# A change to a kernel

A Trainium2 kernel in raw Bass. Each change is traced through the code before it is run; then its result is given, and at the end why.

## The inputs

From the reference program:

~~~python
D_MODEL = 1024
BATCH = 1
SEQ = 256
DEPTH = 2
N_HEADS = 8
N_KV_HEADS = 2
HEAD_DIM = 64
Q_PER_KV = N_HEADS // N_KV_HEADS
ATTN_WIDTH = N_HEADS * HEAD_DIM
KV_WIDTH = N_KV_HEADS * HEAD_DIM
N_BRANCH = 3
CMP_LEN = 32
CMP_STRIDE = 16
CMP_HIDDEN = 128
SEL_LEN = 64
SEL_TOPK = 16
N_LOCAL_SEL = 2
WINDOW = 512
Q_BLOCK = 64
CONV_WIDTH = D_MODEL // 2
CONV_KERNEL = 31
MIX_WIDTH = ATTN_WIDTH + CONV_WIDTH
IN_WIDTH = ATTN_WIDTH + 6 * KV_WIDTH + N_HEADS * N_BRANCH + 2 * CONV_WIDTH
ROPE_THETA = 500000.0
ROPE_DIM = HEAD_DIM // 4
D_FF = 7 * D_MODEL // 2
N_EXPERTS = 8
TOP_K = 2
MOE_BLOCK = 128
EPS = 1e-6
MEM_LEN = 256
MLA_HEADS = 6
MLA_NOPE = 64
MLA_ROPE = 32
MLA_V = 64
MLA_Q_RANK = 256
MLA_KV_RANK = 128
ROPE_THETA_2 = 10000.0
DIFF_HEADS = 6
DIFF_HD = 32
MOBA_HEADS = 4
MOBA_HD = 64
MOBA_BLOCK = 256
MOBA_TOPK = 3
MOBA_Q_CHUNK = 32
Q_BLOCK_2 = 128
CROSS_HEADS = 4
CROSS_HD = D_MODEL // CROSS_HEADS
D_FF_2 = 4 * D_MODEL
NEG = -1e30
N_ALIBI = DIFF_HEADS + MOBA_HEADS
def setup_inputs(seed=0):
    out = dict(first_inputs(seed))
    for name, value in second_inputs(seed + 1).items():
        if name != "x":
            out[name + "_2"] = value
    return out
def setup_inputs(seed=0):
    import zlib
    import numpy as np
    out = dict(_drawn_inputs(seed))
    spreads = {}
    factors = {'q_norm_g': 4.873,
     'k_norm_g': 3.84,
     'cmp_pos_k': 6.464,
     'attn_norm_2': 4.487,
     'mla_q_norm_2': 8.0,
     'mla_kv_norm_2': 8.0,
     'diff_lambda_q1_2': 5.278,
     'diff_lambda_k1_2': 8.0,
     'diff_sub_norm_2': 7.083,
     'cross_norm_2': 8.0,
     'mem_norm_2': 8.0,
     'mlp_norm_2': 2.89,
     'final_norm_2': 2.845}
    for name, (base, spread) in spreads.items():
        noise = np.random.default_rng([zlib.crc32(name.encode()), seed]).standard_normal(out[name].shape)
        drawn = base * np.exp(spread * noise) if base else spread * noise
        out[name] = jnp.asarray(drawn.astype(out[name].dtype))
    for name, factor in factors.items():
        out[name] = (out[name] * factor).astype(out[name].dtype)
    return out
~~~

## The kernel

This version passes the check below. Parts that the changes do not touch are left out, as marked.

~~~python
from contextlib import ExitStack
import numpy as np
import concourse.bass as bass
from concourse import mybir
F32 = mybir.dt.float32
F32R = mybir.dt.float32r
I32 = mybir.dt.int32
U32 = mybir.dt.uint32
ALU = mybir.AluOpType
ACT = mybir.ActivationFunctionType
AX = mybir.AxisListType.X
P = 128
S = 256
T = S // P
D = 1024
KC = D // P
# ... lines 17 to 20 left out
HEADS, KV_HEADS, HD = 8, 2, 64
QPK = HEADS // KV_HEADS
ATTN_W = HEADS * HD
CMP_LEN, CMP_STRIDE, CMP_HID = 32, 16, 128
NCMP = (S - CMP_LEN) // CMP_STRIDE + 1
CONV_CH, TAPS = 512, 31
CC = CONV_CH // P
PE_TAPS = 28
# ... lines 29 to 35 stand in the diff
IN1 = 2328
F1 = 3584
J1 = F1 // 512
EXPERTS = 8
SLOTS = P
MLA_H, NOPE, MROPE, MLA_V, QRANK, KVR = 6, 64, 32, 64, 256, 128
DIFF_H, DIFF_D = 6, 32
MOBA_H = 4
CROSS_H, CROSS_D = 4, 256
# ... lines 45 to 55 left out
HALF = KC // 2
# ... lines 57 to 68 left out
def build(nc, a, out):
    ctx = ExitStack()
    with ctx:
# ... lines 72 to 75 left out
        PS = ctx.enter_context(nc.psum_tensor("PS", [P, 8, BANK], F32))
# ... lines 77 to 79 left out
        X = sb("X", [P, T, D])
        H = sb("H", [P, T, D])
        ht_at = nc.sbuf_base
        HTh = sb("HTh", [P, KC, S], F32R)
        HTl = sb("HTl", [P, KC, S], F32R)
        proj = sb("proj", [P, T, IN2])
# ... lines 86 to 92 left out
        ident = sb("ident", [P, P])
        ones = sb("ones", [P, P])
        mean_w = sb("mean_w", [P, P])
        before = sb("before", [P, P])
# ... lines 97 to 118 left out
        row_rs = sb("row_rs", [P, 2, T])
# ... lines 120 to 128 left out
        kc_sb = sb("kc_sb", [16, 4, HD])
# ... lines 130 to 144 left out
        QT = scr[:, 0:24 * S].rearrange("p (m s) -> p m s", s=S)
        CT = scr[:, 4096:4096 + CC * (S + TAPS - 1)].rearrange("p (c s) -> p c s", c=CC)
        Y = scr[:, 5248:5248 + CC * S].rearrange("p (c s) -> p c s", c=CC)
# ... lines 148 to 150 left out
        CQT = QT[:, 12:15, :]
# ... lines 152 to 161 left out
        sil = projf[:, 0:1024].rearrange("p (t n) -> p t n", t=T)
# ... lines 163 to 180 left out
        w_half = sem("w_half")
        lin_full = sem("lin_full")
        lin_out = sem("lin_out")
# ... lines 184 to 210 left out
        conv_step = sem("conv_step")
        far_taps = sem("far_taps")
        far_full = sem("far_full")
        far_out = sem("far_out")
# ... lines 215 to 230 left out
        router_a = sem("router_a")
# ... lines 232 to 260 left out
        def col1(layer, name, n=1, off=0):
            c = layer * C1W + C1[name] + off
            return cols[:, c:c + n]
        def col2(layer, name, n=1, off=0):
# ... lines 265 to 267 left out
        def raw_slot(r, k, n, rows=P):
            return ring[0:rows, r % RING, 0:k * n].rearrange("p (k n) -> p k n", k=k)
        def split_slot(i, k, n):
# ... lines 271 to 280 stand in the diff
        def heads_of(ap, n):
            return ap.rearrange("p (h d) -> p h d", h=n)
        def places(un):
            return list(range(4))[un["slots"]]
        def pt_order(units, extras, x):
# ... lines 286 to 293 left out
        def tok(t):
            return slice(t * P, t * P + P)
        def nsa_units():
            out_ = []
            for br in (1, 2, 0):
                for j in range(2):
                    for t in range(T):
                        heads = [(g, 2 * j + i) for g in range(KV_HEADS) for i in range(2)]
                        q = [QT[64 * g:64 * g + HD, i, tok(t)] for g, i in heads]
                        if br == 0:
                            kl, kbs, needs = NCMP, [NCMP], 1
                            key = [kcT[64 * g:64 * g + HD, 0:NCMP] for g, _ in heads]
                            val = [[kc_sb[0:NCMP, 2 + g, :]] for g, _ in heads]
                            bias = ("shared", cmask[:, t, 0:NCMP])
                        else:
                            kl, kbs, needs = (t + 1) * P, None, 0
# ... lines 310 to 317 left out
        def mla_units():
            out_ = []
            for b0, n in ((0, 2), (2, 1)):
                for t in range(T):
                    kl = (t + 1) * P
                    sc, val = [], []
                    for a in range(2):
                        for b in range(b0, b0 + n):
                            r = 64 * a
                            sc.append([(QT[r:r + NOPE, 12 + b, tok(t)], QT[r:r + NOPE, 18 + b, 0:kl]),
                                       (QT[r:r + MROPE, 15 + b, tok(t)], QT[r:r + MROPE, 21, 0:kl])])
                            val.append([VV[:, kb, 2 * b + a, :] for kb in range(t + 1)])
                    dst = H[:, t, 0:MLA_H * MLA_V].rearrange("p (b a d) -> p a b d", a=2, b=3)[:, :, b0:b0 + n, :]
                    out_.append(unit(t, kl, sc, ("shared", causal[:, S - kl:]), 96 ** -0.5, val, MLA_V, ("plain",), dst,
                                     needs=7))
            return out_
        def diff_units(layer):
            out_ = []
            for ha, hb in ((0, 2), (1, 3), (4, 5)):
                for t in range(T):
                    kl = (t + 1) * P
                    sc, val, slopes = [], [], []
                    scale = DIFF_D ** -0.5
                    for k in range(2):
                        for h in (ha, hb):
                            r, slot = (64 * (h % 2) + k * DIFF_D, h // 2) if h < 4 else (k * DIFF_D, h - 2)
                            sc.append([(QT[r:r + DIFF_D, slot, tok(t)], QT[r:r + DIFF_D, 4 + slot, 0:kl])])
                            val.append([proj[:, kb, DV0 + h * 64:DV0 + h * 64 + 64] for kb in range(t + 1)])
                            slopes.append(-SLOPES[h] / scale)
                    dst = heads_of(H[:, t, 384:768], DIFF_H)[:, ha:hb + 1:hb - ha, :]
                    out_.append(unit(t, kl, sc, ("slopes", dist[:, t, 0:kl], slopes), scale, val, 64, ("diff", layer), dst))
            return out_
        def moba_units():
            out_ = []
            for t in range(T):
                kl = (t + 1) * P
                sc, val = [], []
                order = [2 * b + a for a in range(2) for b in range(2)]
                for h in order:
                    r = 64 * (h % 2)
                    sc.append([(QT[r:r + 64, 8 + h // 2, tok(t)], QT[r:r + 64, 10 + h // 2, 0:kl])])
                    val.append([proj[:, kb, MV0 + h * 64:MV0 + h * 64 + 64] for kb in range(t + 1)])
# ... lines 360 to 366 stand in the diff
            for g in range(2):
                for t in range(T):
                    hs = (2 * g, 2 * g + 1)
# ... lines 370 to 376 stand in the diff
            for h in range(0, n_heads, 2):
                k = min(2, n_heads - h)
                srcs = [src[:, t, base + (h + i) * width:base + (h + i + 1) * width]
                        for i in range(k) for t in range(T)]
                target = QT if dst is None else dst
                out_.append((srcs, target[0:width, dst0 + h:dst0 + h + k, :], None))
# ... lines 383 to 389 left out
        for v, c0 in enumerate((KCMP0, VCMP0)):
# ... lines 391 to 404 left out
        def chunks_batch(chunks, slot, rows=P):
            return ([c for chunk in chunks for c in chunk], QT[0:rows, slot:slot + len(chunks), :], None)
        def plain_chunk(src, c0, n=P):
# ... lines 408 to 410 left out
        t_diff = []
        for c0, slot in ((DQ0, 0), (DK0, 4)):
            t_diff.append(chunks_batch([plain_chunk(proj, c0), plain_chunk(proj, c0 + P)], slot))
            t_diff.append(chunks_batch([plain_chunk(proj, c0 + 256, 64), plain_chunk(proj, c0 + 320, 64)], slot + 2, 64))
        t_moba = [chunks_batch([plain_chunk(proj, c0 + P * b) for b in range(2)], slot)
                  for c0, slot in ((MQ0, 8), (MK0, 10))]
        qn, kn = ([plain_chunk(src, P * b) for b in range(3)] for src in (proj, H))
        qr = [plain_chunk(QR.rearrange("p t h d -> p t (h d)"), P * b) for b in range(3)]
# ... lines 419 to 425 stand in the diff
        IN1_BLOCKS = [(GLU_A0, 512), (GLU_G0, 512), (0, 512), (512, 512), (1024, 280)]
        IN2_BLOCKS = [(0, 416), (416, 512), (928, 512), (1440, 512), (1952, 384)]
        raw_of, size_of, pe_done = [], [], []
        def plan():
# ... lines 430 to 438 left out
            def linear(widths):
                for n in widths:
                    split(HALF * n)
                    c.lin += T
                    split(HALF * n, (lin_full, c.lin))
# ... lines 444 to 611 left out
        def _(pool):
# ... lines 613 to 625 left out
            def far_tap_matrices(layer, j0, j1):
                for j in range(j0, j1):
                    pool.tensor_scalar(far_matrix(j), ident[:], col1(layer, "cw", 1, FAR * TAPS + j), None,
                                       ALU.mult).then_inc(far_taps, 1)
# ... lines 630 to 645 left out
            pool.affine_select(out=causal[:, P:S], in_=causal[:, P:S], compare_op=ALU.is_ge, fill=MASKED,
                               base=0, pattern=[[-1, P]], channel_multiplier=1).then_inc(const_ok, 1)
            for t in range(T):
                pool.affine_select(out=cmask[:, t, :], in_=cmask[:, t, :], compare_op=ALU.is_ge, fill=MASKED,
                                   base=t * P - (CMP_LEN - 1), pattern=[[-CMP_STRIDE, 16]],
                                   channel_multiplier=1).then_inc(const_ok, 1)
            pool.affine_select(out=cvalid[:, 0:1], in_=cvalid[:, 0:1], compare_op=ALU.is_ge, fill=0.0,
                               base=-(CMP_LEN - 1), pattern=[[0, 1]], channel_multiplier=1).then_inc(const_ok, 1)
            pool.wait_ge(const_ok, 1)
            pool.wait_ge(cols_ld, 16)
            pool.iota(slot_no[:], pattern=[[1, P]], base=0, channel_multiplier=0,
                      allow_small_or_imprecise_dtypes=True).then_inc(const_ok, 1)
            for layer in range(LAYERS):
                row_power(0)
# ... lines 660 to 672 stand in the diff
                row_power(0)
                power(4, 12)
                row_power(1, 0, 0)
# ... lines 676 to 678 left out
        def _(pe):
            c = Count()
            turned_at = {}
            def piece():
                c.piece += 1
                c.raw += 1
                pe.wait_ge(w_lo, c.piece)
                return c.piece - 1
            def plain(k, n, rows=P):
# ... lines 688 to 690 left out
            def product(out_, hi, lo, w, wcol, start, stop):
                high, low = (part[wcol] for part in w)
                pe.matmul(out_, hi, high, start=start, stop=False)
                pe.matmul(out_, hi, low, start=False, stop=False)
                return pe.matmul(out_, lo, high, start=False, stop=stop)
            def lin_bank():
                if c.lin >= 4:
                    pe.wait_ge(lin_out, c.lin - 3)
                c.lin += 1
                return 4 + (c.lin - 1) % 4
            def linear(n, late=None, mid=None, after_tile=None, halves=(0, 1), ready=None):
                banks = [lin_bank() for _ in range(T)]
                for step, half in enumerate(halves):
                    if step == 1 and late:
                        late()
                    w = split_slot(piece(), HALF, n)
                    for t in range(T):
                        normed(half, t)
                        for i in range(HALF):
                            kc = half * HALF + i
                            if ready and i % 2 == 0:
                                ready(kc // 2, step, t)
                            mm = product(PS[:, banks[t], 0:n], HTh[:, kc, tok(t)], HTl[:, kc, tok(t)], w,
                                         (slice(None), i), (step, i) == (0, 0), (step, i) == (1, HALF - 1))
                        if step == 1:
                            mm.then_inc(lin_full, 1)
                        if (step, t) == (0, 0) and after_tile:
                            after_tile()
                    if step == 0:
                        mm.then_inc(w_half, 1)
                        if mid:
                            mid()
# ... lines 723 to 740 left out
            def linear_plain(lhs, k, n_all, n):
                w = plain(k, n_all)
                for c0 in range(0, n_all, n):
                    for t in range(T):
                        bank = lin_bank()
                        for kc in range(k):
                            mm = pe.matmul(PS[:, bank, 0:n], lhs(kc, t), w[:, kc, c0:c0 + n],
                                           start=(kc == 0), stop=(kc == k - 1))
                        mm.then_inc(lin_full, 1)
            def turn(batches):
                for srcs, dst, gain in batches:
                    if c.turn >= 4:
                        pe.wait_ge(turn_out, c.turn - 3)
                    off = 0
                    for s in srcs:
                        rows, width = s.shape[0], s.shape[1]
                        mm = pe.transpose(PS[0:width, c.turn % 4, off:off + rows], s, ident[0:rows, 0:rows])
                        off += rows
                    mm.then_inc(turned, 1)
                    c.turn += 1
# ... lines 761 to 786 left out
            def added(n):
                pe.wait_ge(lin_out, n)
# ... lines 789 to 795 left out
            def rows(n=1):
                c.misc += n
                pe.wait_ge(rows_ready, c.misc)
            def attention(units, extras={}, tail=None, amid={}):
# ... lines 800 to 819 left out
                def probs(i, before_turns=None):
# ... lines 821 to 831 left out
                    for x, (srcs, dst, _) in zip(extra[before_x:], extras.get(i, ())):
# ... lines 833 to 835 left out
                        for k, s in enumerate(srcs):
                            rows, width = s.shape[0], s.shape[1]
                            mm = pe.transpose(PS[0:width, 4 + x % 2, k * P:k * P + rows], s, ident[0:rows, 0:rows])
                        mm.then_inc(pt_full, 1)
                def values(i):
                    u, un = u0 + i, units[i]
                    pe.wait_ge(pt_out, first[i] + len(un["kbs"]))
# ... lines 843 to 846 left out
                    dv = un["dv"]
                    for m, vs in enumerate(un["values"]):
                        for kb, v in enumerate(vs):
                            mm = pe.matmul(PS[:, o_bank(un, u), m * dv:(m + 1) * dv],
                                           PT[0:un["kbs"][kb], u % 2, kb, m, :], v,
                                           start=(kb == 0), stop=(kb == len(vs) - 1))
                    mm.then_inc(o_full, 1)
# ... lines 854 to 861 stand in the diff
                        if (i, 0) in amid:
                            amid[i, 0]()
                        if i <= n:
                            probs(i - 1, before_turns)
                        if (i, 1) in amid:
                            amid[i, 1]()
                        if i == n and tail:
                            tail[1](u0 + tail[0])
                        if i >= 2:
                            values(i - 2)
                        if (i, 2) in amid:
                            amid[i, 2]()
                    if not tail:
                        pe.wait_ge(o_out, u0 + n)
                return begin, finish
            def ffn(chunks, gated, after_tile, turns):
                parts = 2 if gated else 1
                def hidden(j):
                    for g in range(parts):
                        for half in range(2):
                            w = split_slot(piece(), HALF, 512)
                            for t in range(T):
# ... lines 884 to 889 left out
                                for i in range(HALF):
                                    kc = half * HALF + i
# ... lines 892 to 897 left out
                            if not (g == parts - 1 and half == 1):
                                mm.then_inc(w_half, 1)
# ... lines 900 to 950 left out
                def unread(n):
                    for k in range(n):
                        pe.matmul(PS[:, 2 * (k % 2), :], HTh[:, k % HALF, tok(k % T)],
                                  HTh[:, 0:2, :].rearrange("p k s -> p (k s)"), start=True, stop=True)
# ... lines 955 to 1076 left out
            for layer in range(LAYERS):
# ... lines 1078 to 1093 left out
                mm.then_inc(lin_full, 1)
                for v in range(2):
# ... lines 1096 to 1101 left out
                    mm.then_inc(lin_full, 1)
                rows()
                turn(t_nsa)
                kc_bank = lin_bank()
                pe.wait_ge(lin_out, c.lin - 1)
                for v in range(2):
                    mm = pe.transpose(PS[:, kc_bank, 256 + 30 * v:286 + 30 * v], t_hid[v], ident[0:2 * NCMP, 0:2 * NCMP])
# ... lines 1109 to 1118 stand in the diff
                    lin_bank()
                    pe.wait_ge(conv_step, (layer + 1) * len(CONV_OPS))
                    pe.wait_ge(far_out, layer + 1)
                    for k in range(CC):
                        mm = pe.matmul(ln_mean, mean_w[:], Y[:, k, :], start=(k == 0), stop=(k == CC - 1))
                    mm.then_inc(lin_full, 1)
                def channel_var():
# ... lines 1126 to 1131 left out
                    mm.then_inc(lin_full, 1)
                def channel_scale():
# ... lines 1134 to 1136 left out
                    mm.then_inc(lin_full, 1)
                amid = {(i, 1): (lambda i=i: far_taps_of(i)) for i in range(1, 9)}
# ... lines 1139 to 1141 left out
                begin, finish = attention(nsa_units(), nsa_extras, (10, lambda n: turn_after(n, t_mix1[0:1])),
# ... lines 1143 to 1150 left out
                mm.then_inc(lin_full, 1)
# ... lines 1152 to 1156 left out
                for step, ks in enumerate(MIX1_ORDER):
                    for t in range(T):
                        if banks[t] == 6:
                            pe.wait_ge(lin_out, ln_done)
                        elif banks[t] == 7:
                            pe.wait_ge(o_out, c.unit)
# ... lines 1163 to 1168 left out
                mm.then_inc(w_half, 1)
                pe.wait_ge(mixT_ok, layer + 1)
                w = split_slot(piece(), HALF, 512)
                for t in range(T):
# ... lines 1173 to 1175 left out
                    mm.then_inc(lin_full, 1)
# ... lines 1177 to 1182 left out
            for layer in range(LAYERS):
                base = c.lin
                if layer == 0:
                    for half in range(2):
                        turn_half(X, half)
                    linear(IN2_BLOCKS[0][1])
                else:
                    linear_by_tile(IN2_BLOCKS[0][1], last_tile)
                linear(IN2_BLOCKS[1][1])
                rows()
                turn(t_latent(layer))
# ... lines 1194 to 1203 stand in the diff
                u0 = c.unit
                def unread(i):
                    pe.wait_ge(sm_ready, u0 + i)
                    bank = 2 * ((u0 + i + 1) % 2)
# ... lines 1208 to 1218 stand in the diff
                x0 = c.lin
                linear(512, after_tile=lambda: turn_half(MEM, 1))
                linear(512)
                linear(512, mid=lambda: (added(x0 + 4), turn(t_cross_k[0:2])))
                linear(512, after_tile=lambda: turn(t_cross_k[2:4]),
                       mid=lambda: (added(x0), pe.wait_ge(turn_out, c.turn), turn_half(X, 0)))
                linear(512, after_tile=lambda: turn_half(X, 1))
                q0 = c.lin
                begin, finish = attention(cross_units(), cross_extras,
# ... lines 1228 to 1236 left out
        def _(act):
            c = Count()
            past_moe = [False]
            def ahead():
                limit = len(raw_of) if past_moe[0] else before_moe
                while c.split < min(c.piece + AHEAD, limit):
# ... lines 1243 to 1248 left out
                    act.activation(Wh[:, i % SPLITS, 0:n], ring[:, r % RING, 0:n], ACT.Copy).then_inc(w_hi, 1)
# ... lines 1250 to 1269 left out
            def turn_mix(batches):
                for srcs, dst, gain in batches:
                    act.wait_ge(turned, c.turn + 1)
                    act.activation(dst, PS[:, c.turn % 4, :].rearrange("p (m s) -> p m s", m=2),
                                   ACT.Copy).then_inc(mix_hi, 1)
                    c.turn += 1
            def take(dst, func=ACT.Copy, n=None, rows=P, more=None, scale=1.0):
                c.lin += 1
                act.wait_ge(lin_full, c.lin)
                bank = 4 + (c.lin - 1) % 4
                width = n or dst.shape[-1]
                if more:
                    d2, f2, o2 = more
                    act.activation(dst, PS[0:rows, bank, 0:width], func, scale=scale)
                    return act.activation(d2, PS[0:rows, bank, o2:o2 + d2.shape[-1]], f2, scale=scale).then_inc(lin_out, 1)
                return act.activation(dst, PS[0:rows, bank, 0:width], func, scale=scale).then_inc(lin_out, 1)
            def turn(batches):
                for srcs, dst, gain in batches:
                    act.wait_ge(turned, c.turn + 1)
                    width = dst.shape[0]
                    n = dst.shape[1] * dst.shape[2]
                    src = PS[0:width, c.turn % 4, 0:n].rearrange("p (m s) -> p m s", m=dst.shape[1])
                    if gain is None:
                        act.activation(dst, src, ACT.Copy).then_inc(turn_out, 1)
# ... lines 1294 to 1300 stand in the diff
                def exps(i):
                    u, un = u0 + i, units[i]
                    act.wait_ge(sm_ready, u + 1)
                    if u >= 4:
                        act.wait_ge(o_out, u - 3)
                    for m in range(len(un["scores"])):
                        row = SM[:, u % 2, m, 0:un["kl"]]
                        ins = act.activation(row, row, ACT.Exp, bias=nb[:, u % 2, m:m + 1], scale=un["scale"],
                                             accum_out=sums[:, u % 4, m:m + 1])
                    ins.then_inc(p_ready, 1)
                def copies(i):
                    u, un = u0 + i, units[i]
                    k = len(un["scores"])
                    for kb, size in enumerate(un["kbs"]):
                        x = first[i] + kb
                        act.wait_ge(pt_full, x + 1)
                        if u >= 2:
                            act.wait_ge(o_full, u - 1)
                        act.activation(PT[0:size, u % 2, kb, 0:k, :],
                                       PS[0:size, 4 + x % 2, 0:k * P].rearrange("p (m s) -> p m s", m=k),
                                       ACT.Copy).then_inc(pt_out, 1)
                    before_x = sum(len(extras.get(k, ())) for k in range(i))
                    for x, (srcs, dst, _) in zip(extra[before_x:], extras.get(i, ())):
                        act.wait_ge(pt_full, x + 1)
                        cols_ = sum(s.shape[0] for s in srcs)
                        act.activation(dst, PS[0:dst.shape[0], 4 + x % 2, 0:cols_].rearrange(
                            "p (m s) -> p m s", m=dst.shape[1]), ACT.Copy).then_inc(pt_out, 1)
# ... lines 1328 to 1333 stand in the diff
                        meanwhile[i]()
                    if i == 1:
                        copies(0)
            def ffn(chunks, gated, gains=None):
                parts = 2 if gated else 1
                p0 = c.piece
                for j in range(chunks):
# ... lines 1341 to 1344 left out
                    for t in range(T):
# ... lines 1346 to 1350 left out
                        act.activation(sil[:, t, :], PS[:, bank, :], ACT.Silu if gated else ACT.Relu,
                                       scale=row_rs[:, 0, t:t + 1]).then_inc(hid_act, 1)
                    c.piece += at_turn(j, chunks)
                    ahead()
                    for t in range(T):
                        act.wait_ge(hid_tr, c.hid + 2 * j + t + 1)
                        bank = 2 * t + 1 if gated else 2 * t + j % 2
                        act.activation(hTh[:, j % 2, :, tok(t)], PS[:, bank, :].rearrange("p (k s) -> p k s", k=4),
                                       ACT.Copy).then_inc(hid_hi, 1)
# ... lines 1360 to 1368 left out
            def first_high():
                base, raw = before_moe, raw_of[before_moe - 1] + 1
                for i in range(PRIMED):
                    act.wait_ge(*pe_done[base + i - SPLITS])
                    act.wait_ge(e_ld[(raw + i) % RING], 16)
                    act.activation(Wh[:, (base + i) % SPLITS, :], ring[:, (raw + i) % RING, :],
                                   ACT.Copy).then_inc(e_hi, 1)
            def moe(gains):
                base, raw = before_moe, raw_of[before_moe - 1] + 1
                act.wait_ge(lin_out, c.lin)
                for bank in (4, 5):
                    ins = act.activation(PS[:, bank, :], dist[:].rearrange("p t s -> p (t s)"), ACT.Copy, scale=0.0)
                ins.then_inc(e_down, 2)
                take(logits_T, rows=2 * EXPERTS)
                c.lin += 1
                row_scale()
                for t in range(T):
# ... lines 1386 to 1391 stand in the diff
                    for h in range(2):
                        act.wait_ge(e_gath, first + h)
                        for i in range(HALF):
                            k = h * HALF + i
                            ins = act.activation(xgh[:, k, :], PS[:, 6 + h, i * P:i * P + P], ACT.Copy,
                                                 scale=gains[:, k:k + 1])
                        ins.then_inc(e_xh, 1)
                def output(i):
                    act.wait_ge(e_down, i * J1 + 2)
                    for half in range(2):
                        act.activation(yeh[:, half * 512:half * 512 + 512], PS[:, 4 + half, :],
                                       ACT.Copy).then_inc(e_y, 1)
                def turn_of_expert(it, more):
                    at = [PRIMED]
                    def split_to(n):
                        while at[0] < n:
# ... lines 1408 to 1417 left out
                            act.activation(Wh[:, (base + i) % SPLITS, :], ring[:, (raw + i) % RING, :],
                                           ACT.Copy).then_inc(e_hi, 1)
                            at[0] += 1
                    def silu(j):
# ... lines 1422 to 1424 left out
                        act.activation(sil[:, j % 2, :], PS[:, 2 * (j % 2), :], ACT.Silu).then_inc(e_act, 1)
                    def high_turned(j):
                        act.wait_ge(e_tr, it * J1 + (j + 1))
                        act.activation(hmh[:], PS[:, 2 * (j % 2), :].rearrange("p (k s) -> p k s", k=4),
                                       ACT.Copy).then_inc(e_th, 1)
# ... lines 1430 to 1432 left out
                    for j in range(1, J1):
                        split_to(6 * j + AHEAD)
                        high_turned(j - 1)
                        if j == 1:
                            act.wait_ge(e_dt, it + 1)
                            act.activation(dispT[:].rearrange("p t s -> p (t s)"), PS[:, 6, 0:2 * P],
                                           ACT.Copy).then_inc(e_dts, 1)
# ... lines 1440 to 1448 left out
                high_rows(1)
                with act.Fori(0, last) as it:
# ... lines 1451 to 1460 stand in the diff
                if layer == 0:
                    act.wait_ge(cols_ld, 16)
                    norm(col1(layer, "attn", 8), BY_HALF[0:2])
                    ahead()
                    norm(col1(layer, "attn", 8), BY_HALF[2:4])
                for k, (c0, n) in enumerate(IN1_BLOCKS):
# ... lines 1467 to 1472 left out
                    for t in range(T):
                        rs_t = row_rs[:, 0, t:t + 1]
                        if k == 2:
                            c.lin += 1
                            act.wait_ge(lin_full, c.lin)
                            act.activation(proj[:, t, 0:ATTN_W].rearrange("p (q g d) -> p g q d", g=KV_HEADS, q=QPK),
                                           PS[:, 4 + (c.lin - 1) % 4, :].rearrange("p (g q d) -> p g q d", g=KV_HEADS, q=QPK),
                                           ACT.Copy, scale=rs_t).then_inc(lin_out, 1)
                        elif k < 2:
                            take(proj[:, t, c0:c0 + n], ACT.Sigmoid if k == 1 else ACT.Copy, scale=rs_t)
                        elif k == 3:
                            c.lin += 1
                            act.wait_ge(lin_full, c.lin)
                            src = PS[:, 4 + (c.lin - 1) % 4, :]
                            act.activation(proj[:, t, KCMP0:KCMP0 + 256], src[:, 0:256], ACT.Copy, scale=rs_t)
                            act.activation(two_heads(t, KSLC0), src[:, 256:512].rearrange("p (a b) -> p a b", a=2),
                                           ACT.Copy, scale=rs_t).then_inc(lin_out, 1)
                        else:
                            c.lin += 1
                            act.wait_ge(lin_full, c.lin)
# ... lines 1493 to 1495 left out
                            act.activation(proj[:, t, GATE0:GATE0 + 24], src[:, 256:280], ACT.Sigmoid,
                                           scale=rs_t).then_inc(lin_out, 1)
# ... lines 1498 to 1506 left out
                    if k < 4:
                        for j in range(k * PE_TAPS // 4, (k + 1) * PE_TAPS // 4):
                            ins = act.activation(tap_matrix(j), ident[:], ACT.Copy,
                                                 scale=col1(layer, "cw", 1, (CC - 1) * TAPS + j))
                        ins.then_inc(taps_ready, 1)
                c.lin += 1
                act.wait_ge(lin_full, c.lin)
                act.activation(Y[:, CC - 1, :], PS[:, 4 + (c.lin - 1) % 4, 0:S], ACT.Identity,
                               bias=col1(layer, "cb", 1, CC - 1)).then_inc(lin_out, 1)
                for v in range(2):
                    take(hid_rows_sb[:, v, :], ACT.Gelu_apprx_tanh, rows=2 * NCMP)
                turn(t_nsa)
                act.wait_ge(turned, c.turn + 1)
# ... lines 1520 to 1527 stand in the diff
                for k in range(CC):
                    if k == 2:
                        turn_mix(t_mix1[1:2])
                    act.activation(Y[:, k, :], Y[:, k, :], ACT.Silu, bias=col1(layer, "lnb", 1, k),
                                   scale=col1(layer, "lng", 1, k)).then_inc(mixT_hi, 1)
# ... lines 1533 to 1541 left out
            for layer in range(LAYERS):
                if layer == 0:
                    ahead()
                    norm(col2(layer, "attn", 8), BY_HALF)
                def take_block(k):
# ... lines 1547 to 1552 stand in the diff
                            c.lin += 1
                            act.wait_ge(lin_full, c.lin)
                            src = PS[:, 4 + (c.lin - 1) % 4, 0:3 * width].rearrange("p (h d) -> p h d", h=3)
# ... lines 1556 to 1560 left out
                            ins.then_inc(lin_out, 1)
                def another():
                    c.piece += 1
                    ahead()
                for k in range(4):
# ... lines 1566 to 1568 left out
                        row_scale()
                    take_block(k)
                    if k == 1:
# ... lines 1572 to 1583 stand in the diff
                ahead()
                add_out(col2(layer, "mem", 8))
                for n in range(4):
# ... lines 1587 to 1619 left out
        def _(dve):
# ... lines 1621 to 1715 left out
            def rotate_apart(q, cos, sin):
                r = [rt[:, i, 0:MLA_H * 16].rearrange("p (n h) -> p n h", n=MLA_H) for i in range(4)]
                x1, x2 = q[:, 0:MLA_H, 0:16], q[:, 0:MLA_H, 16:32]
                cb, sb_ = (v.unsqueeze(1).to_broadcast([P, MLA_H, 16]) for v in (cos, sin))
# ... lines 1720 to 1741 left out
                    last.then_inc(signal, 1)
            def conv_ops(layer, k0, k1):
                for k in range(k0, k1):
# ... lines 1745 to 1751 stand in the diff
                    if (j, ch) != (PE_TAPS, CC - 1):
                        dve.wait_ge(conv_step, layer * len(CONV_OPS) + CONV_OPS.index((j - 1, ch)) + 1)
                    dve.scalar_tensor_tensor(out=Y[:, ch, :], in0=src, scalar=w, in1=Y[:, ch, :],
                                             op0=ALU.mult, op1=ALU.add).then_inc(conv_step, 1)
            def attention(units, extras={}, between=None):
                u0, count = c.unit, len(units)
                first, _, c.pt = pt_order(units, extras, c.pt)
                c.unit += count
                def mask(i):
                    u, un = u0 + i, units[i]
                    n, kl = len(un["scores"]), un["kl"]
                    dve.wait_ge(sc_full, u + 1)
                    if i >= 2:
                        dve.wait_ge(pt_full, first[i - 2] + len(units[i - 2]["kbs"]))
# ... lines 1766 to 1771 left out
                            ins = dve.tensor_tensor_reduce(tile[:, m, :], raw[:, m, :], un["bias"][1], 1.0, -3e38,
                                                           ALU.add, ALU.max, mx[:, u % 2, m:m + 1])
# ... lines 1774 to 1776 left out
                            ins = dve.scalar_tensor_tensor(out=tile[:, m, :], in0=un["bias"][1], scalar=s,
                                                           in1=raw[:, m, :], op0=ALU.mult, op1=ALU.add)
# ... lines 1779 to 1781 left out
                    dve.tensor_scalar(nb[:, u % 2, 0:n], mx[:, u % 2, 0:n], -un["scale"], None,
                                      ALU.mult).then_inc(sm_ready, 1)
# ... lines 1784 to 2089 left out
            for layer in range(LAYERS):
# ... lines 2091 to 2174 left out
                def between(i, n):
                    if i == 1:
                        dve.wait_ge(lin_out, base + 14)
                        sq = norm_tmp[0:NCMP, 0:2 * HD].rearrange("p (h d) -> p h d", d=HD)
                        seq(dve.tensor_tensor(sq, kk, kk, ALU.mult))
                        seq(dve.tensor_reduce(st[0:NCMP, 0:2], sq, AX, ALU.add))
                        eps_in(2, HD)
                    elif i == 3:
                        power()
# ... lines 2184 to 2189 stand in the diff
                        dve.wait_ge(lin_out, c.lin)
                        dve.tensor_tensor(SQ, Y, Y, ALU.mult).then_inc(ln_sq, 1)
                    elif i == 11:
                        bank_of()
                        dve.tensor_scalar(st[:, 0:T], ln_var, EPS, None, ALU.add).then_inc(pow_in, 1)
                    elif i == 12:
                        power()
                        for t in range(T):
                            dve.tensor_scalar(diag[:, t, :], ident[:], rs[:, t:t + 1], None, ALU.mult).then_inc(
                                (lin_out, ln_diag)[t], 1)
                    elif i == 13:
                        turn_mix(t_mix1_lo[0:1], t_mix1[0:1])
                        bank_of()
                        scale = ln_mean.unsqueeze(1).to_broadcast([P, CC, S])
                        dve.tensor_tensor(Y, Y, scale, ALU.mult).then_inc(lin_out, 1)
# ... lines 2205 to 2208 left out
                for k in range(CC):
# ... lines 2210 to 2212 left out
                    dve.wait_ge(mixT_hi, layer * CC + k + 1)
# ... lines 2214 to 2222 left out
            for layer in range(LAYERS):
# ... lines 2224 to 2232 left out
                base = c.lin
# ... lines 2234 to 2237 left out
                dve.wait_ge(lin_out, base + 2)
# ... lines 2239 to 2251 left out
                dve.wait_ge(lin_out, base + 10)
                for t in range(T):
                    sin, cos = sin_cos(24 + 16 * t, 16)
# ... lines 2255 to 2264 stand in the diff
                        for t in range(T):
                            view = H[:, t, 384:768]
                            seq(dve.tensor_tensor(norm_tmp[:], view, view, ALU.mult))
# ... lines 2268 to 2338 left out
    rows = []
# ... lines 2340 to 2359 left out
~~~

## The check

Each version is built for the chip and then run in the instruction-level simulator with its race detector on. The run must end, and the outputs must be finite and agree with the reference within bounds. A version can fail by a data race, a semaphore race, a deadlock, NaN or inf, wrong values, a read of memory that it has not written, or a refusal by the build. The simulator fills memory that was never written with NaN and refuses most reads of bytes that still belong to an earlier tile. The race detector takes semaphore waits and drains, with what follows from them, as order. Queue order serves between TensorE's matmuls and transposes, except in the row-tile case below; on another engine it does not order a compute instruction's write after an earlier compute instruction's read, whatever the distance. It also counts as data races, when nothing orders them, two engines on one PSUM bank and 32-partition quadrant, reads included; two matmuls from different row tiles of one tiling mode into one bank and quadrant; and two Pool instructions in which different Q7 cores both read or both write the same 16 partitions, the cores being counted from each operand's start partition. A wait on an engine's compute instruction covers its earlier compute instructions. Most reads of SBUF or PSUM bytes last written under another tensor's name are refused, padding included.

## Change 1, to the kernel above

~~~diff
--- before.py
+++ after.py
@@ -29,7 +29,8 @@
 UNREAD = 3
 LIN1 = 21
 FAR = CC - 2
-CONV_OPS = [(j, ch) for j in range(TAPS) for ch in range(FAR)] + [(j, CC - 1) for j in range(PE_TAPS, TAPS)]
+FAR_TAPS = 20
+CONV_OPS = [(j, ch) for j in range(TAPS) for ch in range(FAR + (j >= FAR_TAPS))] + [(j, CC - 1) for j in range(PE_TAPS, TAPS)]
 Q0, KCMP0, VCMP0, KSLC0, VSLC0, KWIN0, VWIN0, GATE0, GLU_A0, GLU_G0 = (
     0, 768, 896, 512, 1024, 640, 1152, 1280, 1304, 1816)
 NORMED = HEADS + 2 * KV_HEADS
@@ -271,10 +272,10 @@
             return [w[:, i % SPLITS, 0:k * n].rearrange("p (k n) -> p k n", k=k) for w in (Wh, Wl)]
         def bc4(ap, n):
             return ap.unsqueeze(2).to_broadcast([ap.shape[0], ap.shape[1], n])
-        def unit(t, kl, scores, bias, scale, values, dv, end, dst, kbs=None, needs=0):
+        def unit(t, kl, scores, bias, scale, values, dv, end, dst, kbs=None, needs=0, one=True):
             n = len(scores)
             apart = 2 if n == 2 and dv < P else 1
-            return dict(t=t, kl=kl, one=end[0] == "nsa", scores=scores, bias=bias, scale=scale, values=values, dv=dv, end=end, dst=dst,
+            return dict(t=t, kl=kl, one=one, scores=scores, bias=bias, scale=scale, values=values, dv=dv, end=end, dst=dst,
                         kbs=kbs or [P] * (kl // P), needs=needs, slots=slice(0, n * apart, apart))
         def o_bank(un, u):
             return 7 if un["one"] else 6 + u % 2
@@ -360,7 +361,7 @@
                 scale = 64 ** -0.5
                 bias = ("slopes", dist[:, t, 0:kl], [-SLOPES[DIFF_H + h] / scale for h in order])
                 dst = H[:, t, 768:1024].rearrange("p (b a d) -> p a b d", a=2, b=2)
-                out_.append(unit(t, kl, sc, bias, scale, val, 64, ("plain",), dst, needs=2))
+                out_.append(unit(t, kl, sc, bias, scale, val, 64, ("plain",), dst, needs=4))
             return out_
         def cross_units():
             out_ = []
@@ -370,7 +371,7 @@
                     sc = [[(CQT8[:, 2 * h + c, tok(t)], CKT8[:, 2 * h + c, :]) for c in range(2)] for h in hs]
                     val = [[proj[:, kb, D + h * CROSS_D:D + (h + 1) * CROSS_D] for kb in range(2)] for h in hs]
                     dst = heads_of(H[:, t, 2 * g * CROSS_D:2 * (g + 1) * CROSS_D], 2)
-                    out_.append(unit(t, S, sc, None, CROSS_D ** -0.5, val, CROSS_D, ("plain",), dst, needs=2 * g))
+                    out_.append(unit(t, S, sc, None, CROSS_D ** -0.5, val, CROSS_D, ("plain",), dst, needs=2 * g, one=False))
             return out_
         def heads_batch(src, base, width, n_heads, dst0, dst=None):
             out_ = []
@@ -419,7 +420,7 @@
         kr = [plain_chunk(H, 768)]
         mla_chunks = qn + qr + kn + kr
         t_mla = [chunks_batch(mla_chunks[k:k + 2], 12 + k) for k in range(0, 10, 2)]
-        mix_extras = {i: [b] for i, b in enumerate(t_moba + t_mla)}
+        mix_extras = {0: t_moba[0:1], 2: t_mla[0:1], 3: t_mla[1:2], 4: t_moba[1:2], 5: t_mla[2:4], 6: t_mla[4:5]}
         def t_latent(layer):
             return [([proj[:, t, k * P:k * P + P] for t in range(T)], CQT[:, k:k + 1, :],
                      col2(layer, "qn", 1, k) if k < 2 else col2(layer, "kvn")) for k in range(3)]
@@ -660,13 +661,14 @@
                 pool.wait_ge(lin_full, layer * LIN1 + 10)
                 far_tap_matrices(layer, 0, 6)
                 power(24)
-                far_tap_matrices(layer, 6, TAPS)
+                far_tap_matrices(layer, 6, FAR_TAPS)
                 power(2, T)
                 row_power(0)
             pool.memset(dispT[:].bitcast(F32), 0.0).then_inc(zeroed, 1)
             second, raw = before_moe + 1, raw_of[before_moe - 1] + 2
             pool.wait_ge(e_hi, PRIMED)
             pool.wait_ge(e_lo, 1)
+            pool.wait_ge(router_a, 2)
             pool.tensor_tensor(Wl[:, second % SPLITS, :], ring[:, raw % RING, :], Wh[:, second % SPLITS, :].bitcast(F32),
                                ALU.subtract).then_inc(e_lo, 1)
             for layer in range(LAYERS):
@@ -854,8 +856,8 @@
                 def begin():
                     for i in range(2):
                         scores(i)
-                def finish(before_turns=None):
-                    pe.wait_ge(lin_out, c.lin)
+                def finish(before_turns=None, drained=None):
+                    pe.wait_ge(lin_out, drained or c.lin)
                     for i in range(1, n + 2):
                         if 2 <= i < n:
                             scores(i)
@@ -1109,10 +1111,10 @@
                 mm.then_inc(turned, 1)
                 c.turn += 1
                 def far_taps_of(i):
-                    for j in range((i - 1) * TAPS // 8, i * TAPS // 8):
-                        pe.wait_ge(far_taps, layer * TAPS + j + 1)
+                    for j in range((i - 1) * FAR_TAPS // 8, i * FAR_TAPS // 8):
+                        pe.wait_ge(far_taps, layer * FAR_TAPS + j + 1)
                         mm = pe.matmul(PS[:, 6, 0:S], far_matrix(j), CT[:, FAR, j:j + S], start=(j == 0),
-                                       stop=(j == TAPS - 1))
+                                       stop=(j == FAR_TAPS - 1))
                     if i == 8:
                         mm.then_inc(far_full, 1)
                 def channel_mean():
@@ -1194,10 +1196,7 @@
                 linear(IN2_BLOCKS[2][1])
                 pe.wait_ge(turn_out, c.turn)
                 linear_plain(lambda kc, t: CQT[:, kc, tok(t)], 2, 576, 288)
-                linear(IN2_BLOCKS[3][1])
-                linear_plain(lambda kc, t: CQT[:, 2, tok(t)], 1, 768, 384)
-                pe.wait_ge(lin_out, base + 6)
-                turn(t_diff)
+                linear(IN2_BLOCKS[3][1], mid=lambda: (added(base + 6), turn(t_diff)))
                 def mixed(n):
                     rows()
                     turn_after(n, t_mixed[0:2])
@@ -1208,11 +1207,34 @@
                     for k in range(UNREAD):
                         pe.matmul(PS[:, bank + k % 2, :], HTh[:, k % CC, tok(k % T)], HTh[:, 0:2, :].rearrange("p k s -> p (k s)"),
                                   start=True, stop=True)
-                begin, finish = attention(diff_units(layer) + moba_units() + mla_units(), mix_extras, (8, mixed),
-                                          {(i, 0): (lambda i=i: unread(i)) for i in range(1, 12)})
-                linear(IN2_BLOCKS[4][1], mid=begin)
-                rows()
-                finish()
+                late = []
+                bank_6 = base + 16 - (base + 1) % 4
+                def last_block(t, half):
+                    n = IN2_BLOCKS[4][1]
+                    if t == 0:
+                        late.append(split_slot(piece(), HALF, n))
+                    if half == 0:
+                        added((bank_6, base + 17)[t])
+                        c.lin += 1
+                    for i in range(HALF):
+                        kc = half * HALF + i
+                        mm = product(PS[:, 6, 0:n], HTh[:, kc, tok(t)], HTl[:, kc, tok(t)], late[half], (slice(None), i),
+                                     kc == 0, kc == KC - 1)
+                    if half == 1:
+                        mm.then_inc(lin_full, 1)
+                    elif t == 1:
+                        mm.then_inc(w_half, 1)
+                amid = {(i, 0): (lambda i=i: unread(i)) for i in range(6, 12)}
+                for i in range(2 * T):
+                    amid[i + 1, 0] = lambda i=i: last_block(i // 2, i % 2)
+                first_block = amid[1, 0]
+                amid[1, 0] = lambda: (first_block(), added(base + 16))
+                amid[2, 2] = rows
+                amid[5, 0] = lambda: (added(base + 18), unread(5))
+                begin, finish = attention(diff_units(layer) + moba_units() + mla_units(), mix_extras, (8, mixed), amid)
+                begin()
+                linear_plain(lambda kc, t: CQT[:, 2, tok(t)], 1, 768, 384)
+                finish(drained=bank_6)
                 turn_after(c.unit - 2, t_mixed[2:3])
                 mixed_linear(MIX_ORDER, c.unit)
                 linear(512, mid=lambda: (pe.wait_ge(mem_ld, 16 * (layer + 1)), turn_half(MEM, 0)))
@@ -1294,7 +1316,7 @@
                     else:
                         act.activation(dst, src, ACT.Copy, scale=gain).then_inc(turn_out, 1)
                     c.turn += 1
-            def attention(units, extras={}, meanwhile={}):
+            def attention(units, extras={}, meanwhile={}, ahead_of={}):
                 u0, n = c.unit, len(units)
                 first, extra, c.pt = pt_order(units, extras, c.pt)
                 c.unit += n
@@ -1328,6 +1350,8 @@
                 for i in range(n + 1):
                     if i >= 2:
                         copies(i - 1)
+                    if i in ahead_of:
+                        ahead_of[i]()
                     if i < n:
                         exps(i)
                     if i in meanwhile:
@@ -1386,6 +1410,7 @@
                     act.activation(H[:, t, :], X[:, t, :], ACT.Copy, scale=row_rs[:, 0, t:t + 1]).then_inc(h_rows, 1)
                 act.wait_ge(gate_in, 1)
                 act.activation(rt8[:, 8, 0:T], rt8[:, 7, 0:T], ACT.Exp).then_inc(gate_ok, 1)
+                act.activation(sil[:, 0, 0:8], ident[:, 0:8], ACT.Silu)
                 act.wait_ge(routed, 1)
                 last = act.value_load(nit[0:1, 1:2], min_val=EXPERTS - 1, max_val=2 * EXPERTS - 1)
                 def high_rows(first):
@@ -1451,10 +1476,6 @@
                     turn_of_expert(it, True)
                 turn_of_expert(last, False)
                 output(last + 1)
-            def take_far(layer):
-                act.wait_ge(far_full, layer + 1)
-                act.activation(Y[:, FAR, :], PS[:, 6, 0:S], ACT.Identity,
-                               bias=col1(layer, "cb", 1, FAR)).then_inc(far_out, 1)
             def two_heads(t, c0):
                 return proj[:, t, c0:c0 + 2 * (VSLC0 - KSLC0)].rearrange("p (a b) -> p a b", a=2)[:, :, 0:KV_HEADS * HD]
             for layer in range(LAYERS):
@@ -1520,8 +1541,7 @@
                 act.activation(hid[:].rearrange("p v n -> p (v n)"), PS[:, 4 + c.lin % 4, 256:316], ACT.Copy).then_inc(turn_out, 1)
                 c.turn += 1
                 attention(nsa_units(), nsa_extras,
-                          {0: lambda: take(kc_sb[0:NCMP, :, :].rearrange("p a b -> p (a b)"), rows=NCMP),
-                           8: lambda: take_far(layer)})
+                          {0: lambda: take(kc_sb[0:NCMP, :, :].rearrange("p a b -> p (a b)"), rows=NCMP)})
                 c.lin += 3
                 turn_mix(t_mix1[0:1])
                 act.wait_ge(lin_out, c.lin)
@@ -1547,6 +1567,12 @@
                     c0, n = IN2_BLOCKS[k]
                     for t in range(T):
                         take(proj[:, t, c0:c0 + n], scale=row_rs[:, 0, t:t + 1])
+                def take_last(t):
+                    c0, n = IN2_BLOCKS[4]
+                    c.lin += 1
+                    act.wait_ge(lin_full, c.lin)
+                    act.activation(proj[:, t, c0:c0 + n], PS[:, 6, 0:n], ACT.Copy,
+                                   scale=row_rs[:, 0, t:t + 1]).then_inc(lin_out, 1)
                 def take_heads(parts, width):
                     for half in range(2):
                         for t in range(T):
@@ -1572,12 +1598,11 @@
                         turn(t_latent(layer))
                     elif k == 2:
                         take_heads((QN, QR), NOPE + MROPE)
+                        turn(t_diff)
                     elif k == 3:
                         take_heads((KN, VV), NOPE + MLA_V)
-                turn(t_diff)
-                another()
                 attention(diff_units(layer) + moba_units() + mla_units(), mix_extras,
-                          {0: lambda: (another(), take_block(4))})
+                          {0: another, 4: another}, {2: lambda: take_last(0), 4: lambda: take_last(1)})
                 turn_mix(t_mixed)
                 c.lin += 4
                 c.piece += 2
@@ -1745,7 +1770,7 @@
                     j, ch = CONV_OPS[k]
                     src = CT[:, ch, j:j + S]
                     w = col1(layer, "cw", 1, ch * TAPS + j)
-                    if j == 0:
+                    if (j, ch) in ((0, 0), (0, 1), (FAR_TAPS, FAR)):
                         dve.tensor_scalar(Y[:, ch, :], src, w, col1(layer, "cb", 1, ch), ALU.mult,
                                           ALU.add).then_inc(conv_step, 1)
                         continue
@@ -2184,6 +2209,10 @@
                         heads_norm(kk, 0, 2, HD, bc[0:NCMP, layer * B1W + HD:layer * B1W + 2 * HD], 0)
                         sin, cos = sin_cos(16, 8)
                         rotate(kk[:, :, 0:8], kk[:, :, 8:16], cos[0:NCMP, :], sin[0:NCMP, :], 2, 8, rows_ready)
+                    elif i == 8:
+                        dve.wait_ge(far_full, layer + 1)
+                        dve.wait_ge(conv_step, (layer + 1) * len(CONV_OPS))
+                        dve.tensor_tensor(Y[:, FAR, :], PS[:, 6, 0:S], Y[:, FAR, :], ALU.add).then_inc(far_out, 1)
                     elif i == 10:
                         bank_of()
                         dve.tensor_tensor(Y, Y, ln_mean.unsqueeze(1).to_broadcast([P, CC, S]), ALU.subtract).then_inc(lin_out, 1)
@@ -2255,10 +2284,10 @@
                     rotate_apart(QR[:, t, :, :], cos, sin)
                     rotate_copies(proj[:, t, KR0:KR0 + MROPE], KR4[:, t, :, :], cos, sin,
                                   rows_ready if t == T - 1 else None)
-                c.piece += 3
+                c.piece += 1
                 ahead()
                 def between(i, n):
-                    if i == 1:
+                    if i in (0, 2, 5):
                         c.piece += 1
                         ahead()
                     elif i == 8:
~~~

### Trace

1. Hunks in diff order.
   - `FAR_TAPS = 20`: `CONV_OPS` gains channel 2 for taps 20 to 30.
   - `unit` takes `one=True`, so `o_bank` is 7 for all but cross units.
   - moba `needs` becomes 4; cross units get `one=False`; `mix_extras` is regrouped.
   - Pool builds 20 far matrices and waits `router_a` 2 before writing a `Wl` slot.
   - `finish` takes `drained`.
   - PE far taps use bank 6, `far_taps`, `far_full`.
   - In the second layer loop, `t_diff` turns move into block 3, the 768-wide product follows `begin`, and block 4 becomes `last_block` in bank 6 inside attention.
   - ACT gains `ahead_of`, a Silu into `sil[:, 0, 0:8]` and `take_last`, and loses `take_far`.
   - DVE starts Y channel 2 itself, adds bank 6 at `between` 8, and counts pieces at 0, 2, 5.

2. Convolution counts. FAR = 4 - 2 = 2. Taps 0 to 19 cover channels 0, 1; taps 20 to 30 cover 0, 1, 2; channel 3 adds taps 28 to 30. The length is 40 + 33 + 3 = 76, and every `conv_step` wait uses `len` or `index`. Op (20, 2) overwrites with bias `cb`; (21, 2) waits for (20, 2); (28, 3) is exempt from the `j - 1` lookup. No missing index remains.

3. Far matrices. Pool emits j = 0 to 5, then 6 to 19: 20 increments per layer. PE bounds `i * 20 // 8` are 0, 2, 5, 7, 10, 12, 15, 17, 20. Layer 1 starts by waiting for 21 and ends at 40. `start` falls on j = 0, `stop` on 19, and `far_full` rises at i = 8. Taps 0 to 19 on PE plus 20 to 30 on DVE make all 31.

4. The addition. `tensor_tensor(Y[:, FAR, :], PS[:, 6, 0:S], Y[:, FAR, :], ALU.add)` has one PSUM input, which the Trainium skill's PSUM page allows on VectorE. The full `conv_step` wait orders it after channel 2's last DVE write, and `far_full` after the matmuls; `channel_mean` waits `far_out`. The old bias in `take_far` now enters at (20, 2), so it counts once.

5. Can `between` 8 wait for a PE that waits for DVE? `far_full` follows `probs(7)` in PE loop 8, needing exps(7) and mask(7). Before that, loop 7 does values(5) in bank 7, which needs unit 4's output. DVE's loop over masks and ends is left out, so that end's place is unseen. The `conv_step` wait also needs all 76 operations issued earlier on DVE; those call sites are left out too. No printed line forms a cycle.

6. Does early initialisation of Y channel 2 overwrite anything? Y starts at scr 5248, so channel 2 is 5760 to 6015, inside QT slots 22 and 23. The NSA queries printed use slots 0 and 1. After layer 0, the DVE waits `mixT_hi` for each channel before leaving the mix, which orders ACT's Silu there before layer 1's write.

7. Linear counts in the second layer loop. Blocks 0 to 2 end at base + 6, the 576 product at +10, block 3 at +12, the 768 product at +16, and block 4 gives +17 and +18. Bank 6 belongs to counts equal to 3 modulo 4, and `bank_6 = base + 16 - (base + 1) % 4` is always 3 modulo 4 and within base + 13 to base + 16. Thus `added(bank_6)` names the last normal owner of bank 6.

8. Are other banks drained? `finish(drained=bank_6)` is weaker than the old wait. Loop 1 runs `first_block(), added(base + 16)` at (1, 0), before `probs(0)` transposes into bank 4 or 5 and before values(0) in loop 2 writes bank 7. That closes the weaker start. Later bank 6 owners come after `added(base + 18)` at (5, 0).

9. Block 4 by hand. Loop 1: t 0, half 0, `start` at kc 0. Loop 2: half 1, kc 4 to 7, `stop`, `lin_full` = base + 17. Loop 3: `added(base + 17)`, t 1 half 0, then `w_half`. Loop 4: half 1, `lin_full` = base + 18. `late` holds both slots. The first slot is released by `w_half` and the second by the final `lin_full`, matching the plan's pair. No other tensor operation is printed in bank 6 while block 4 runs, so no zero region is cleared midway.

10. ACT waits. At i = 2, copies(1) precedes `take_last(0)`; PE issues half 1 and then `probs(1)` in loop 2, so both waits are met. PE loop 3 then gets base + 17. At i = 4, copies(3) precedes `take_last(1)`, and loop 4 supplies both. PE (5, 0) gets base + 18. The copies' `o_full` waits name values(0) or values(1), already issued.

11. Extras. Order is moba 0, mla 0, mla 1, moba 1, mla 2 and 3, mla 4. Unit 6 needs four; extra 4 runs in loop 5 and `scores(6)` in loop 6. Unit 8 needs seven; extra 6 runs in loop 7. `rows` at (2, 2) precedes mla 0 in loop 3. Slot 14, once CQT, is overwritten after the 768 product, by ACT behind later PE transposes. kr in H from 768 is transposed in loop 7, before values(6) in loop 8. The column constants are left out; moba 1 is delayed until base + 18, so a key block straddling block 4 is covered.

12. Moved `t_diff`. PE emits it between the halves of block 3 after `added(base + 6)`; ACT takes it at k = 2 after the 576 heads, which PE issued earlier. ACT reaches k = 3 afterwards, so no crossing.

13. Piece counts. DVE: 3 + 1 becomes 1 + 3, equal. ACT: two before, two after. Does ACT's `another` after exps(0) wait for loop 3's `w_half`? It would, if AHEAD equalled SPLITS and that call counted block 4's first half; PE would then stop at `probs(1)` for exps(1). AHEAD, SPLITS and the earlier ACT increments are left out, so this stays open rather than shown. DVE's call at 2 needs only mask(1) done to reach loop 3, and the ones at 0 and 5 look back.

14. Remaining places. The tiny Silu writes `sil` after `gate_in`, and ident is a written constant. Its earlier cross-engine readers lie behind the router's chain, mostly left out. The Pool wait on `router_a` only adds order; its incrementers are left out.

15. Weighing: no printed line yields a fault. The riskiest new access is `last_block` in bank 6, closed by `added((bank_6, base + 17)[t])` and `added(base + 18)`. The leading doubt is a hang, from ACT's first `another` or from `between` 8, both resting on omitted lines. A pass is the forecast.

Verdict before the run: it passes the check (chance of passing: 66 in 100).

### Result

The version passed the check.

## Why change 1 passed

A near version failed with a data race:

~~~text
PsumBankConflict: PSUM bank conflict (core 0): Activation READ(PS) and the earlier PE WRITE(PS) both use PSUM bank 6, partitions 0-31, and nothing orders them: the earlier instruction is PE instruction #7213 and engine Activation is only synchronized with PE instructions through #7200.
Prior Instruction I-5126 :  PE Matmult out=[dt.float32@PS_set+3072:[[4096, 128], [1, 384]]] in=[dt.float32r@Wh_set+1152:[[6144, 128], [1, 384]], dt.float32r@HTl_set+768:[[2048, 128], [1, 128]]] start_tensor_calc=False stop_tensor_calc=False tile_size=(128, 128) tile_position=(0, 0) 
[cut]
~~~

From that version to this one:

~~~diff
--- before.py
+++ after.py
@@ -1209,4 +1209,5 @@
                                   start=True, stop=True)
                 late = []
+                bank_6 = base + 16 - (base + 1) % 4
                 def last_block(t, half):
                     n = IN2_BLOCKS[4][1]
@@ -1214,5 +1215,5 @@
                         late.append(split_slot(piece(), HALF, n))
                     if half == 0:
-                        added(base + (13, 17)[t])
+                        added((bank_6, base + 17)[t])
                         c.lin += 1
                     for i in range(HALF):
@@ -1234,5 +1235,5 @@
                 begin()
                 linear_plain(lambda kc, t: CQT[:, 2, tok(t)], 1, 768, 384)
-                finish(drained=base + 13)
+                finish(drained=bank_6)
                 turn_after(c.unit - 2, t_mixed[2:3])
                 mixed_linear(MIX_ORDER, c.unit)
~~~

`last_block` writes bank 6 without `lin_bank`, so it must know which earlier count last used that bank. `lin_bank` gives count n bank 4 + (n - 1) % 4, so bank 6 belongs to counts equal to 3 modulo 4. The 768 product takes base + 13 to base + 16. `bank_6 = base + 16 - (base + 1) % 4` is always the one of those four that equals 3 modulo 4, and `added((bank_6, base + 17)[t])` holds the first write until ACT has read it.

The near version waited for base + 13, which is right only when base is 2 modulo 4. Otherwise the owner is base + 14, + 15 or + 16. Its message fits: the PE write at `PS_set+3072` is 3072 / 512 = bank 6, with 384 columns; `HTl_set+768` and `Wh_set+1152` give kc 3, t 0, so it is the last matmul of `first_block`. The Activation READ is not named; likely it is the `take_heads` copy of the 768 product. Base is not printed.

The deciding rule is the checker's: two engines on one bank and quadrant need order. The Trainium skill's PSUM page makes it a hardware error too.

The trace in hindsight. Step 7 decided it, with step 8: it recounts base + 10, + 12, + 16 and shows `bank_6` always names bank 6's last owner.

Two false steps. Step 6: "The NSA queries printed use slots 0 and 1". In `nsa_units` the pairs are `(g, 2 * j + i)` with j and i in 0 and 1, and that second value indexes QT, so the queries use slots 0 to 3; these are still clear of slots 22 and 23, so step 6's conclusion stands. Step 10: "The copies' o_full waits name values(0) or values(1)". That holds for copies(2) and copies(3); copies(1), run at i = 2, waits `o_full` for u - 1 = u0, a count met by the preceding units. The conclusion stands.

The open hang doubts of steps 5 and 13 (`between` 8, ACT's first `another`) rested on left-out lines; the run settles both for the simulator only. Steps 11 and 14 also left column constants and `router_a` increments open; the pass reports no fault there.

To carry over. When a block is written into a fixed PSUM bank outside a rotating allocator, compute which earlier count last owned that bank for every residue of the counter, and check that the wait covers that count, which a fixed offset may not.
